# A change to a kernel

A Trainium2 kernel in Tile for eight cores. Each change is traced through the code before it is run; then its result is given, and at the end why.

## The inputs

From the reference program:

~~~python
D_MODEL = 1024
BATCH = 1
SEQ = 1024
DEPTH = 2
GRID_W = 64
CTX_LEN = 256
D_MIX = D_MODEL
HEAD_DIM = 64
A_WIDTH = D_MIX // 2
A_HEADS = A_WIDTH // HEAD_DIM
A_KV_HEADS = A_HEADS // 4
A_GROUP = A_HEADS // A_KV_HEADS
B_WIDTH = D_MIX // 4
B_GROUPS = B_WIDTH // HEAD_DIM
CHUNK = 128
C_WIDTH = D_MIX // 4
C_HEADS = C_WIDTH // HEAD_DIM
C_QK_DIM = HEAD_DIM // 2
D_FF = 256 * ((8 * D_MODEL // 3 + 255) // 256)
CONV_W = 3
Q_BLOCK = 128
ROPE_THETA = 10000.0
EPS = 1e-6
N_MOD = 6
IN_SIZES = (A_WIDTH, A_KV_HEADS * HEAD_DIM, A_KV_HEADS * HEAD_DIM,
            B_WIDTH, B_WIDTH,
            C_WIDTH, C_WIDTH, C_WIDTH)
IN_SPLITS = tuple(int(s) for s in np.cumsum(IN_SIZES)[:-1])
D_IN = int(sum(IN_SIZES))
kernel_name = "hybrid_headgroup_dit_block"
_drawn_inputs = setup_float32
def setup_float32(seed: int = 0) -> dict:
    key = jax.random.key(0)
    ks = jax.random.split(key, 26)
    nrm = lambda k, shp: jax.random.normal(k, shp, jnp.float32)
    L, D = DEPTH, D_MODEL
    return {
        "x": nrm(ks[0], (BATCH, SEQ, D)),
        "c": nrm(ks[1], (BATCH, D)),
        "ctx": nrm(ks[2], (BATCH, CTX_LEN, D)),
        "c_ctx": nrm(ks[3], (D,)),
        "w_mod": nrm(ks[4], (L, D, N_MOD * D)) * (0.5 * D ** -0.5),
        "b_mod": nrm(ks[5], (L, N_MOD * D)) * 0.01,
        "g_pre_mix": 1.0 + 0.02 * nrm(ks[6], (L, D)),
        "g_post_mix": 1.0 + 0.02 * nrm(ks[7], (L, D)),
        "w_in": nrm(ks[8], (L, D, D_IN)) * D ** -0.5,
        "gq_a": 1.0 + 0.02 * nrm(ks[9], (L, HEAD_DIM)),
        "gk_a": 1.0 + 0.02 * nrm(ks[10], (L, HEAD_DIM)),
        "gv_b": 1.0 + 0.02 * nrm(ks[11], (L, B_WIDTH)),
        "w_s": nrm(ks[12], (L, B_GROUPS, CHUNK, CHUNK)) * CHUNK ** -0.5,
        "b_s": nrm(ks[13], (L, B_GROUPS, CHUNK)) * 0.02,
        "lam_q1": nrm(ks[14], (L, C_QK_DIM)) * 0.1,
        "lam_k1": nrm(ks[15], (L, C_QK_DIM)) * 0.1,
        "lam_q2": nrm(ks[16], (L, C_QK_DIM)) * 0.1,
        "lam_k2": nrm(ks[17], (L, C_QK_DIM)) * 0.1,
        "g_sub_c": 1.0 + 0.02 * nrm(ks[18], (L, HEAD_DIM)),
        "w_out": nrm(ks[19], (L, D_MIX, D)) * D_MIX ** -0.5,
        "g_pre_ffn": 1.0 + 0.02 * nrm(ks[20], (L, D)),
        "g_post_ffn": 1.0 + 0.02 * nrm(ks[21], (L, D)),
        "w_up": nrm(ks[22], (L, D, 2 * D_FF)) * D ** -0.5,
        "w_conv": nrm(ks[23], (L, CONV_W, 2 * D_FF)) * CONV_W ** -0.5,
        "b_conv": nrm(ks[24], (L, 2 * D_FF)) * 0.02,
        "w_down": nrm(ks[25], (L, D_FF, D)) * D_FF ** -0.5,
    }
def setup_float32(seed=0):
    import zlib
    import numpy as np
    out = dict(_drawn_inputs(seed))
    spreads = {}
    factors = {'g_pre_mix': 6.336,
     'g_post_mix': 6.464,
     'gq_a': 8.0,
     'gk_a': 8.0,
     'gv_b': 8.0,
     'b_s': 8.0,
     'lam_q1': 8.0,
     'lam_k1': 6.3,
     'lam_q2': 5.409,
     'lam_k2': 3.505,
     'g_sub_c': 55.915,
     'g_pre_ffn': 5.271,
     'g_post_ffn': 7.007,
     'b_conv': 5.467}
    for name, (base, spread) in spreads.items():
        noise = np.random.default_rng([zlib.crc32(name.encode()), seed]).standard_normal(out[name].shape)
        drawn = base * np.exp(spread * noise) if base else spread * noise
        out[name] = __import__('jax').numpy.asarray(drawn.astype(out[name].dtype))
    for name, factor in factors.items():
        out[name] = (out[name] * factor).astype(out[name].dtype)
    return out
def setup_inputs():
    return {k: jnp.asarray(v).astype(jnp.bfloat16) for k, v in setup_float32(0).items()}
~~~

## The kernel

This version passes the check below. Parts that the changes do not touch are left out, as marked.

~~~python
import numpy as np
import ml_dtypes
import concourse.bass as bass
from concourse import mybir
F32 = mybir.dt.float32
BF = mybir.dt.bfloat16
H16 = mybir.dt.float16
AF = mybir.ActivationFunctionType
ALU = mybir.AluOpType
AX = mybir.AxisListType
L = 2
D = 1024
KT = 8
NX = 128
NC = 32
C0 = 130
NT = 162
NFF = 22
EPS = 1e-6
ALL8 = [list(range(8))]
# ... lines 21 to 67 left out
def _body(tc, nc, ins, outs, es, math):
# ... lines 69 to 73 left out
    wk = es.enter_context(tc.sbuf_pool(name="wk", bufs=2))
    def wtile():
        return wpool.tile([128, 4096], BF, name="wt")
# ... lines 77 to 80 left out
    def A(*args, **kw):
        i = nc.scalar.activation(*args, **kw)
        if args[2] not in (AF.Copy, AF.Square, AF.Identity):
            if fence[0] is not None:
                order(i, fence[0])
            fence[1].append(i)
        return i
    def act_set(name):
        if fence[2] == name:
            return
        i = nc.scalar.preload_act_table_set(name)
        for s in fence[1]:
            order(i, s)
        if fence[0] is not None:
            order(i, fence[0])
        fence[:] = [i, [], name]
    strict = [False, None]
    def mm(*args, **kw):
        i = nc.tensor.matmul(*args, **kw)
        if strict[0]:
            if strict[1] is not None:
                order(i, strict[1])
            strict[1] = i
        return i
# ... lines 105 to 116 left out
    LNEXP, GELU, SILU = "natural_log_exp_and_others", "gelu_apprx_tanh_and_others", "silu_and_others"
# ... lines 118 to 131 left out
    held = {}
# ... lines 133 to 136 left out
    def release(name, trigger):
        for i in held.pop(name, []):
            tc.add_manual_dep(i.ins, getattr(trigger, "ins", trigger).name,
                              mybir.DependencyInfo(mybir.DependencyClass.Sync, mybir.DependencyReason.DATA), reason="after the exchange")
# ... lines 141 to 176 left out
    def load_win(l):
        W[l]["in"] = [None] * 4
        for b in (1, 0, 3, 2):
            hold = None if l > 0 else ("mod" if b != 2 else "k0")
            wv = wtile()[:].rearrange("p (k f) -> p k f", k=8)
            ld(hold, out=wv, in_=ins["w_in"][l][:, b * 512:b * 512 + 512].rearrange("(k p) f -> p k f", p=128))
            W[l]["in"][b] = wv
            if l == 0 and b == 1:
                ld("mod", out=rope[:].rearrange("p a b -> p (a b)"),
                   in_=rtab[bass.ds(pid, 1), :, :].rearrange("o p f -> (o p) f"))
    def load_rest(l):
        W[l]["out"] = []
        for b in range(2):
            wv = (act.tile([128, 4096], BF, name="gt16") if b else wk.tile([128, 4096], BF, name="xa", bufs=1))[:].rearrange("p (k f) -> p k f", k=8)
            ld("kc%d" % l, out=wv, in_=ins["w_out"][l][:, b * 512:b * 512 + 512].rearrange("(k p) f -> p k f", p=128))
            W[l]["out"].append(wv)
        W[l]["up"] = []
        W[l]["dn"] = []
        for gi in range(11):
            wv = wtile()[:].rearrange("p (k s f) -> p k s f", k=8, s=2)
            for s in range(2):
                c = s * 2816 + gi * 256
                ld("kc%d" % l, out=wv[:, :, s, :], in_=ins["w_up"][l][:, c:c + 256].rearrange("(k p) f -> p k f", p=128))
            W[l]["up"].append(wv)
            if gi % 2 == 1 or gi == 10:
                b = gi // 2
                nk = 4 if b < 5 else 2
                w2v = wtile()[:, 0:nk * 1024].rearrange("p (k f) -> p k f", k=nk)
                ld("kc%d" % l, out=w2v, in_=ins["w_down"][l][b * 512:b * 512 + nk * 128, :].rearrange("(k p) f -> p k f", p=128))
                W[l]["dn"].append(w2v)
# ... lines 207 to 217 left out
    def gather(dst, src, pattern="R p f -> S p R f", **kw):
        with tc.collective(replica_groups=ALL8, shared_outs=[dst], sems=1) as cc:
            (recv,) = cc.sems
            cc.remote_dma_broadcast_einops(dst, src, remote_sem=recv, repeat=pattern, **kw)
            cc.wait_inc(recv, 16, acquire=[dst])
            return cc.last_trigger
    def psum(stack, name, bufs):
        return stack.enter_context(tc.psum_pool(name=name, bufs=bufs, reuse_waits="tile"))
    import contextlib
    st = contextlib.ExitStack()
    pM = psum(es, "pM", 2)
    pS = psum(es, "pS", 1)
    pp = psum(st, "pp", 5)
    def one(shape=None, dt=F32):
        return pp.tile(shape or [128, 512], dt, name="one")
    hT = act.tile([128, KT, NT], H16, name="hT")
    hL = act.tile([128, KT, NT], H16, name="hL")
    yT = act.tile([128, KT, NT], H16, name="yT")
    ksa = act.tile([128, 160], H16, name="ksa")
    ksc = act.tile([128, 2, 2, 160], H16, name="ksc")
    vsrc = act.tile([128, 390], H16, name="vsrc")
    vcs = act.tile([32, 390], H16, name="vcs")
    MS = 64.0
    kala = act.tile([128, 8, 2, 160], H16, name="kala")
    kalc = act.tile([128, 8, 8, 160], H16, name="kalc")
# ... lines 243 to 245 left out
    qc = act.tile([128, 8, NT], H16, name="qc")
# ... lines 247 to 272 left out
    msw = float(np.full(2, MS, np.float16).view(np.float32)[0])
    def fill(ap, v, after=None):
        i = nc.gpsimd.memset(ap.bitcast(F32), v)
        if after is not None:
            order(i, after)
# ... lines 278 to 283 left out
    def small(shape=None, dt=F32):
        return pS.tile(shape or [128, 512], dt, name="ms")
    def cols(dst, src, w, act=False):
        ps = one([128, 1024], BF)
# ... lines 288 to 294 left out
    cT = act.tile([128, KT, 128], F32, name="vall")
    sq0 = wk.tile([128, KT, NT], BF, name="sq", bufs=1)
    sq0c = act.tile([128, KT, 128], BF, name="c_tok")
    for src in (x_tok, c_tok):
        ps = one([128, 8, 128], BF)
        for k in range(KT):
            tr(ps[:, k, :], src[:, 128 * k:128 * k + 128], ident)
        if src is x_tok:
            nc.vector.tensor_copy(xT[:, :, 0:NX], ps[:])
            A(sq0[:, :, 0:NX], ps[:], AF.Square)
        else:
            nc.vector.tensor_copy(xT[:, :, C0:NT], ps[:, :, bass.ds(quarter * 32, 32)])
            A(sq0[:, :, NX:NT], xT[:, :, NX:NT], AF.Square)
# ... lines 308 to 311 left out
    nc.vector.tensor_reduce(mod0[:].rearrange("p a b -> p (a b)"), ms0[:].rearrange("p r f -> p f r"), axis=AX.X, op=ALU.add)
# ... lines 313 to 325 left out
    def late_mod_steps(ps):
        for i in range(80):
            mm(ps[:, 4 * i:4 * i + 4], wm[1 + i // 32][:, 128 * (i % 32):128 * (i % 32) + 128], scv, start=True, stop=True)
            yield
    def late_mod(ps):
        nc.vector.tensor_reduce(mp1[:].rearrange("p (i v) -> p i v", v=2), ps[:, 0:320].rearrange("p (i u v) -> p i v u", u=2, v=2), axis=AX.X, op=ALU.add)
        ms1 = wk.tile([128, 8, 160], F32, name="lt", bufs=1)
        gather(ms1[:], mp1[:])
        return ms1
    def late_mod2(ms1):
        order(nc.vector.tensor_reduce(mod1[:].rearrange("p a b -> p (a b)"), ms1[:].rearrange("p r f -> p f r"), axis=AX.X, op=ALU.add), lastm[0])
        nc.vector.tensor_tensor(mod1[:], mod1[:], vbm[:, 16:96].unsqueeze(2).broadcast_to([128, 80, 2]), op=ALU.add)
        make_gains(0, [1, 2, 3])
        make_gains(1, [0, 1, 2, 3])
    def bcol(v, k0, k1, i, w):
        return v[:, k0:k1, i:i + 1].broadcast_to([128, k1 - k0, w])
    def rstd_of(ps_ap, shape, name):
        r = wk.tile(shape, F32, name=name, bufs=1)
        rv = r[:]
        A(rv, ps_ap, AF.Ln, bias=epst[:])
        A(rv, rv, AF.Exp, scale=-0.5)
        return r
    def colsum(sq, n):
        ps = one()
        for k in range(KT):
            mm(ps[:, 0:n], ones_k, sq[:, k, 0:n], start=(k == 0), stop=(k == KT - 1))
# ... lines 352 to 355 left out
    lastp, lastm, lastc = [None], [None], [None]
    def prestat(src, n, sq=None, name="rs"):
        if sq is None:
            sq = wk.tile([128, KT, NT], BF, name="sq", bufs=1)
            p = None
            for e, k0, k1 in EP:
                i = A(sq[:, k0:k1, 0:n], src[:, k0:k1, 0:n], AF.Square)
# ... lines 363 to 366 left out
    def prenorm(src, n, segs, G, B, dst, sq=None, r=None, pool=False, after=None):
        f = wk.tile([128, KT, NT], F32, name="xa" if pool else "lt", bufs=1)
        if r is None:
            r = prestat(src, n, sq)
        for k0, k1 in HV:
            for a0, a1, v in segs:
                o = (nc.gpsimd if pool else nc.vector).tensor_tensor(f[:, k0:k1, a0:a1], src[:, k0:k1, a0:a1], bcol(G, k0, k1, v, a1 - a0), op=ALU.mult)
                if after is not None:
                    order(o, after)
        for e, k0, k1 in ((nc.gpsimd, 0, 8),) if pool else EP:
# ... lines 377 to 379 left out
            for a0, a1, v in segs:
                lastp[0] = e.tensor_tensor(dst(k0, k1, a0, a1), f[:, k0:k1, a0:a1], bcol(B, k0, k1, v, a1 - a0), op=ALU.add)
        return f
    def lowpart(f, segs, B, hi, lo):
        t = f
        for e, k0, k1 in EV:
            e.tensor_tensor(t[:, k0:k1], f[:, k0:k1], hi[:, k0:k1], op=ALU.subtract)
            for a0, a1, v in segs:
                e.tensor_tensor(lo[:, k0:k1, a0:a1], t[:, k0:k1, a0:a1], bcol(B, k0, k1, v, a1 - a0), op=ALU.add)
    def postnorm(acc, n, segs, G, dst=None):
        sq = wk.tile([128, KT, NT], BF, name="sq", bufs=1)
        f = wk.tile([128, KT, NT], F32, name="xa", bufs=1)
        for b in range(3):
            w = min(3, 8 - 3 * b)
            ab = acc[b][:, 0:w, 0:n]
            A(sq[:, 3 * b:3 * b + w, 0:n], ab, AF.Square)
        r = rstd_of(colsum(sq, n)[:, 0:n], [128, n], "rs")
        for b in range(3):
            w = min(3, 8 - 3 * b)
            for a0, a1, v in segs:
                nc.vector.tensor_tensor(f[:, 3 * b:3 * b + w, a0:a1], acc[b][:, 0:w, a0:a1], bcol(G, 3 * b, 3 * b + w, v, a1 - a0), op=ALU.mult)
        p = None
        for e, k0, k1 in EP:
# ... lines 403 to 405 left out
            p = e.tensor_tensor((dst or xT)[:, k0:k1, 0:n], xT[:, k0:k1, 0:n], f[:, k0:k1, 0:n], op=ALU.add)
    def view3(t):
        return t[:, 0:3 * NT].rearrange("p (a n) -> p a n", a=3)
    SX, SXC = [(0, NX, 0)], [(0, C0, 0), (C0, NT, 1)]
    rtb = cst.tile([128, 4, NT], F32, name="rtb")
    wsT = cst.tile([128, L, 4, 128], BF, name="wsT")
    wsTc = cst.tile([128, 4, 32], BF, name="wsTc")
# ... lines 413 to 417 left out
    g64 = cst.tile([64, 4], BF, name="g64")
    vg = cst.tile([128, 2, 4], F32, name="vg")
    ps = one([128, 1024], BF)
    tr(ps[0:64, 0:4], gqk[:], ident[0:4, 0:4])
    nc.vector.tensor_copy(g64[:], ps[0:64, 0:4])
    ps = one()
    for i in range(2):
        mm(ps[:, 4 * i:4 * i + 4], consts[0:64, 4 + i, :], g64[:], start=True, stop=True)
    nc.vector.tensor_copy(vg[:], ps[:, 0:8].rearrange("p (a b) -> p a b", a=2))
    def make_rtb(l, i):
        for j in range(2):
            o = nc.gpsimd.tensor_scalar(rtb[:, 2 * i + j], rope[:, j], vg[:, j, 2 * i + l:2 * i + l + 1], None, op0=ALU.mult)
            order(o, lastp[0] if l == 0 else lastc[0])
    def late_prep():
# ... lines 432 to 434 left out
        for l in range(L):
            ps = one([128, 8, 128], BF)
            for g in range(4):
                tr(ps[:, g, :], ws_raw[:, 4 * l + g, :], ident)
            A(wsT[:, l], ps[:, 0:4, :], AF.Copy)
        ps = one()
        for i in range(4):
            mm(ps[:, 128 * i:128 * i + 128], consts[0:8, 7 + i, :], bs8[:], start=True, stop=True)
        A(bsb[:].rearrange("p l a q -> p (l a q)"), ps[:], AF.Copy)
        nc.vector.tensor_copy(wsTc[:], wsT[:, 0, :, bass.ds(quarter * 32, 32)])
        nc.vector.tensor_copy(bsbc[:], bsb[:, 0, :, bass.ds(quarter * 32, 32)])
    for l in range(L):
        last = l == L - 1
        win = W[l]["in"]
        wcol = lambda k, c, n: win[c // 512][:, k, c % 512:c % 512 + n]
        nq_ = NX if last else NT
# ... lines 451 to 453 left out
        act_set(LNEXP)
        B0 = modv(l, 0)
        f = prenorm(xT, NT, SXC, gvec[:, l, 0], B0, lambda k0, k1, a0, a1: hT[:, k0:k1, a0:a1], sq=sq0 if l == 0 else None)
        if l == 0:
            make_rtb(0, 1)
            make_rtb(0, 0)
            A(cT[:], psc[:], AF.Copy)
            for k0, k1 in HV:
                A(sq0c[:, k0:k1], cT[:, k0:k1], AF.Square)
        if l > 0:
            nc.gpsimd.memset(qa[64:65], 0.0)
            nc.gpsimd.memset(qc[96:97], 0.0)
        gu = act.tile([128, 2, NT], F32, name="gu")
        def proj(cols_, n, srcs, mid=None):
            pv = view3(one())
            for i, cc_ in enumerate(cols_):
                for si, src in enumerate(srcs):
                    for k in range(KT):
                        mm(pv[:, i, 0:n], cc_(k), src[:, k, 0:n], start=(i == 0 and si == 0 and k == 0),
                           stop=(si == len(srcs) - 1 and k == KT - 1), skip_group_check=True)
# ... lines 474 to 476 left out
        def rope_a1(pv, m, n):
            b16 = wk.tile([128, 2, NT], H16, name="rb")
            sq = wk.tile([128, 2, NT], BF, name="hsq")
            A(b16[:, 0:m, 0:n], pv, AF.Copy)
            A(sq[:, 0:m, 0:n], pv, AF.Square)
            return b16, sq
        def rope_a2(pv, b16, sq, m, n, cs, sn, dsts):
            pr = view3(one())[:, 0:m, 0:n]
            mm(pr, permA, b16[:, 0:m, 0:n], start=True, stop=True)
            pm = view3(one())[:, 0:m, 0:n]
            mm(pm, blk64, sq[:, 0:m, 0:n], start=True, stop=True)
            r = wk.tile([128, 2, NT], F32, name="hr")[:, 0:m, 0:n]
            A(r, pm, AF.Ln, bias=epst[:])
            A(r, r, AF.Exp, scale=-0.5)
            t1 = wk.tile([128, 2, NT], F32, name="t1")[:, 0:m, 0:n]
            t2 = wk.tile([128, 2, NT], F32, name="t2")[:, 0:m, 0:n]
# ... lines 493 to 495 left out
            for p0, p1, a0, a1, d in dsts:
                nc.vector.tensor_tensor(d, t1[p0:p1, :, a0:a1], r[p0:p1, :, a0:a1], op=ALU.mult)
        def rope_c1(pv, n):
            f32 = wk.tile([128, 2, NT], F32, name="qn", bufs=1)[:, :, 0:n]
            A(f32, pv, AF.Copy)
            return f32
        def rope_c2(pv, f32, n, dsts):
            pr = view3(one())[:, 0:2, 0:n]
            mm(pr, permC32[:], f32, start=True, stop=True)
            t1 = wk.tile([128, 2, NT], F32, name="t1")[:, :, 0:n]
            t2 = wk.tile([128, 2, NT], F32, name="t2")[:, :, 0:n]
            nc.vector.tensor_tensor(t1, pv, rope[:, 2, 0:n].unsqueeze(1).broadcast_to([128, 2, n]), op=ALU.mult)
            nc.vector.tensor_tensor(t2, pr, rope[:, 3, 0:n].unsqueeze(1).broadcast_to([128, 2, n]), op=ALU.mult)
            nc.gpsimd.tensor_tensor(t1, t1, t2, op=ALU.add)
            for a0, a1, hi, lo in dsts:
                A(hi, t1[:, :, a0:a1], AF.Copy)
                lastc[0] = nc.gpsimd.tensor_tensor(lo, t1[:, :, a0:a1], hi, op=ALU.subtract)
        def tcol(c):
            return lambda k: wcol(k, c, 128)
        AHEAD = 2
        XK = [("x", r) for r in range(8)]
        CK = [("c", j) for j in range(2)]
        def kstat(kind, h, kt):
            if kind == "a":
                return kala[:, kt[1], h, 0:128] if kt[0] == "x" else kcca[:, h, kt[1], :]
            return kalc[:, kt[1], h, 0:128] if kt[0] == "x" else kccc[:, h, kt[1], :]
        def vmov(kt, h):
            t = vall[:, kt[1]] if kt[0] == "x" else vcall[:, kt[1]]
            return t[:, 65 * h:65 * h + 65]
        def maxima(*args):
            for _ in max_steps(*args):
                pass
        def max_steps(kind, gi, nq, off, withx, na=2, bank=None, defer=None):
            chunks = [(0, 3), (3, 6), (6, 8)]
            qt, kt_, row = (qa, kala, 64) if kind == "a" else (qc, kalc, 96)
# ... lines 531 to 537 stand in the diff
                    hk = gi if kind == "a" else hq
                    mm(dst, qt[:, hq, off:off + nq], kt_[:, ch[0]:ch[1], hk, :], start=True, stop=True)
                def direct():
                    for i in range(nd):
                        for ci, ch in enumerate(chunks):
                            n = (ch[1] - ch[0]) * 160
                            b = pM.tile([128, 512], F32, name="mt")
                            score(b[:, 0:n], i, ch)
                            lastm[0] = nc.vector.tensor_reduce(mx[:, i, ci:ci + 1], b[:, 0:n], axis=AX.X, op=ALU.max)
                            yield
                def copied():
                    for i in range(na):
                        for ci, ch in enumerate(chunks):
                            n = (ch[1] - ch[0]) * 160
                            b = bank()
# ... lines 553 to 559 stand in the diff
                            next(g_)
# ... lines 561 to 571 stand in the diff
                for i in range(4):
                    hq = 4 * gi + i if kind == "a" else 2 * i + gi
                    hk = gi if kind == "a" else hq
                    mm(b[32 * i:32 * i + 32, 0:256], qt[:, hq, off:off + nq], kt_[:, :, hk, 128:160], start=True, stop=True,
                       tile_position=(0, 32 * i), skip_group_check=True)
                yield
                nm = wk.tile([128, 4], BF, name="nm")
                nc.vector.tensor_reduce(nm[:, 0:1], b[:, 0:256], axis=AX.X, op=ALU.max, negate=True)
                mcols = [nm[:, 0:1]]
            def finish():
                b = pS.tile([128, 512], F32, name="ms")
                for i, mc in enumerate(mcols):
                    mm(b[:, 128 * i:128 * i + 128], mc.broadcast_to([128, 128]), ident, start=True, stop=True)
                bv = b[:, 0:4 * nq].rearrange("p (h q) -> p h q", h=4)
                dst = qa[:, 4 * gi:4 * gi + 4, off:off + nq] if kind == "a" else qc[:, :, off:off + nq].rearrange("p (g j) q -> p j g q", j=2)[:, gi]
                turn(A(dst[row:row + 1], bv[row:row + 1], AF.Copy, scale=1.0 / MS))
            if defer is None:
                finish()
            else:
                defer(finish)
        def scores(job, t0):
            kind, gi, nq, off, kts = job[0:5]
            b = pE.tile([128, 2, 512], F32, name="et")
            bv = b[:, :, 0:4 * nq].rearrange("p t (h q) -> p t h q", h=4)
            for t in range(2):
                if kind == "a":
                    mm(bv[:, t], kstat("a", gi, kts[t0 + t]), qa[:, 4 * gi:4 * gi + 4, off:off + nq], start=True, stop=True)
                else:
                    for g in range(4):
                        mm(bv[:, t, g], kstat("c", 2 * g + gi, kts[t0 + t]), qc[:, 2 * g + gi, off:off + nq], start=True, stop=True)
            return bv
        def expo(job, bv):
            nq = job[2]
            pt = wk.tile([128, 2, 4, nq], BF, name="pt%d" % nq, bufs=3)
            turn(A(pt[:], bv, AF.Exp, scale=0.125 if job[0] == "a" else 32.0 ** -0.5))
            return pt
        def values(job, acc, t0, pt):
            kind, gi, nq, off, kts = job[0:5]
            av = acc[0:nq, 0:260].rearrange("p (h e) -> p h e", e=65)
            for t in range(2):
                for i in range(4):
                    kt = kts[t0 + t]
                    mm(av[:, i, :], pt[:, t, i, :], vmov(kt, gi if kind == "a" else 2 + 2 * gi + i // 2),
                       start=(t0 == 0 and t == 0 and i == 0), stop=(t0 + t == len(kts) - 1), skip_group_check=True)
        def normalise(job, acc, end, defer):
            kind, gi, nq, off, kts = job[0:5]
# ... lines 618 to 620 left out
            else:
                accs = wk.tile([128, 260], F32, name="accs")
                turn(A(accs[0:nq], acc[0:nq, 0:260], AF.Copy))
            av = accs[0:nq, 0:260].rearrange("p (h e) -> p h e", e=65)
            if kind == "a":
                rl = wk.tile([128, 4], F32, name="rl")
                y = wk.tile([128, 4, 64], H16, name="yA")
                nc.vector.reciprocal(rl[0:nq], av[:, :, 64])
                e.tensor_tensor(y[0:nq], av[:, :, 0:64], rl[0:nq].unsqueeze(2).broadcast_to([nq, 4, 64]), op=ALU.mult)
                nt_, ydst = 2, yT[:, 2 * gi:2 * gi + 2, off:off + nq]
            else:
                rc = wk.tile([128, 2, 2], F32, name="rc")
                o = wk.tile([128, 2, 64], F32, name="oc")
                o2 = wk.tile([128, 2, 64], F32, name="oc2")
# ... lines 635 to 640 left out
                ss = wk.tile([128, 2], F32, name="ss2")
                for h in range(2):
                    A(o2[0:nq, h], o[0:nq, h], AF.Square, accum_out=ss[0:nq, h:h + 1])
                e.tensor_tensor(o[0:nq], o[0:nq], gs[0:nq, l].unsqueeze(1).broadcast_to([nq, 2, 64]), op=ALU.mult)
                A(ss[0:nq], ss[0:nq], AF.Ln, scale=1.0 / 64, bias=epst[0:nq])
                A(ss[0:nq], ss[0:nq], AF.Exp, scale=-0.5)
                y = wk.tile([128, 2, 64], H16, name="yC")
                e.tensor_tensor(y[0:nq], o[0:nq], ss[0:nq].unsqueeze(2).broadcast_to([nq, 2, 64]), op=ALU.mult)
                nt_, ydst = 1, yT[:, 6 + gi:7 + gi, off:off + nq]
# ... lines 650 to 653 left out
                    ps = pS.tile([128, 8, 128], H16, name="ms")
# ... lines 655 to 659 left out
            else:
                defer(finish)
        jA = (NX, 0, True)
        strict[:] = [True, None]
        ka = proj([tcol(512)], NT, (hT,))
        ka1 = rope_a1(ka, 1, NT)
        if not last:
            rc_ = prestat(cT, 128, sq0c, "rsc")
        def ka_end():
            rope_a2(ka, *ka1, 1, NT, rtb[:, 2], rtb[:, 3],
                    [(0, 128, 0, NX, ksa[:, 0:128].unsqueeze(1)), (0, 128, C0, NT, ksa[:, 128:160].unsqueeze(1))])
            trig = gather(kala[0:64], ksa[:], "R (v p) t -> S p R v t", sizes=dict(v=2))
            release("k%d" % l, trig)
            return trig
        def qa_end(half, pv, b16, sq):
            qh = qa[0:64, 4 * half:4 * half + 4, 0:nq_].rearrange("p (i v) q -> p v i q", v=2)
            rope_a2(pv, b16, sq, 2, nq_, rtb[:, 0], rtb[:, 1], [(0, 64, 0, nq_, qh[:, 0]), (64, 128, 0, nq_, qh[:, 1])])
        ktrig = ka_end()
        q0 = proj([tcol(0), tcol(128)], nq_, (hT,))
        q01 = rope_a1(q0, 2, nq_)
        lowpart(f, SXC, B0, hT, hL)
        if not last:
            hc = act.tile([128, KT, 128], H16, name="ws_raw")
            prenorm(cT, 128, [(0, 128, 1)], gvec[:, l, 0], B0, lambda k0, k1, a0, a1: hc[:, k0:k1, a0:a1], r=rc_, pool=True, after=ktrig)
        q1 = proj([tcol(256), tcol(384)], nq_, (hT,), lambda: qa_end(0, q0, *q01))
        q11 = rope_a1(q1, 2, nq_)
        if l == 0:
            late_prep()
        kcd = kalc[:].rearrange("p r (g j) t -> p r g (j t)", j=2)
# ... lines 689 to 729 stand in the diff
                mm(qcp[:, i, 0:nq_], wcol(k, 1280 + 128 * i, 128), (hT, hL)[si][:, k, 0:nq_], start=(j == 0), stop=(j % 16 == 15), skip_group_check=True)
# ... lines 731 to 786 stand in the diff
        st.close()
        def gate_rest(defer):
            for n_, ((gv, ssq), (src, n, off, wmov, bias)) in enumerate(zip(gvs, gates)):
                A(ssq[:], ssq[:], AF.Ln, scale=1.0 / 256, bias=epst[:])
                A(ssq[:], ssq[:], AF.Exp, scale=-0.5)
                vn = wk.tile([128, 256], H16, name="vn")
                nc.vector.scalar_tensor_tensor(vn[:], gv[:], ssq[:], gvb[:, l], op0=ALU.mult, op1=ALU.mult)
                def finish(vn=vn, n=n, off=off, wmov=wmov, bias=bias):
                    mx_ = small()
                    mxv = mx_[:, 0:2 * n].rearrange("p (a n) -> p a n", a=2)
                    for g in range(4):
                        o = (g % 2) * 64
                        mm(mxv[o:o + 64, g // 2, :], vn[:, 64 * g:64 * g + 64], wmov[:, g, :], start=True, stop=True)
                    tt = wk.tile([128, 2, n], F32, name="gt%d" % n, bufs=1)
                    nc.vector.tensor_tensor(tt[:], mxv, bias, op=ALU.add)
                    nc.gpsimd.tensor_tensor(yT[:, 4:6, off:off + n], tt[:], gu[:, :, off:off + n], op=ALU.mult)
                defer(3 + 2 * n_, finish)
        def lambdas():
            lp = wk.tile([128, 2, L, 32], F32, name="lp", bufs=1)
            order(nc.gpsimd.tensor_tensor(lp[:, 0], lamv[:, 0], lamv[:, 1], op=ALU.mult), lastc[0])
            nc.gpsimd.tensor_tensor(lp[:, 1], lamv[:, 2], lamv[:, 3], op=ALU.mult)
            lsum = cst.tile([128, 2, L], F32, name="lsum")
            order(nc.vector.tensor_reduce(lsum[:], lp[:], axis=AX.X, op=ALU.add), lastm[0])
            A(lsum[:], lsum[:], AF.Exp)
            for ll in range(L):
                li = 0.8 - 0.6 * math.exp(-0.3 * ll)
                nc.vector.scalar_tensor_tensor(neglam[:, ll:ll + 1], lsum[:, 1, ll:ll + 1], -li, lsum[:, 0, ll:ll + 1],
                                               op0=ALU.add, op1=ALU.subtract)
                nc.gpsimd.tensor_scalar(gs[:, ll], gsb[:, ll], 1.0 - li, None, op0=ALU.mult)
        st = contextlib.ExitStack()
        pE = psum(st, "pE%d" % l, 2)
        pA = psum(st, "pA%d" % l, 1)
        X = lambda k, g: (k, g, NX, 0, tuple(XK + CK), True)
        Cx = lambda k, g: (k, g, NC, C0, tuple(CK), False)
        a0, a1, c0, c1 = X("a", 0), X("a", 1), X("c", 0), X("c", 1)
        if last:
            jobs, mjobs = [a0, a1, c0, c1], [c0, c1]
# ... lines 824 to 838 stand in the diff
        def m_stream():
            for m in mjobs:
# ... lines 841 to 852 stand in the diff
            j, t0, pt = waiting.pop(0)
            if t0 == 0:
                accs_of[j] = pA.tile([128, 512], F32, name="ac")
            values(j, accs_of[j], t0, pt)
            if t0 + 2 >= len(j[4]):
                normalise(j, accs_of.pop(j), j is jobs[-1], lambda what: defer(3 if j[0] == "a" else 6, what))
        for j in jobs:
            for t0 in range(0, len(j[4]), 2):
                if t0 == 0:
                    while j not in mdone:
# ... lines 863 to 881 stand in the diff
        strict[0] = False
        st.close()
        st = contextlib.ExitStack()
        pp = psum(st, "pc%d" % l, 1)
        pz = psum(st, "pz%d" % l, 4)
        banks3 = lambda: [pM.tile([128, 512], F32, name="mt"), pM.tile([128, 512], F32, name="mt"), small()]
        n = NX if last else NT
        segs = SX if last else SXC
        wo = W[l]["out"]
        acc3 = banks3()
        accv3 = [view3(a) for a in acc3]
        if True:
            for i, k in enumerate((4, 5, 0, 1, 2, 3, 6, 7)):
                for m in range(8):
                    mm(accv3[m // 3][:, m % 3, 0:n], wo[m // 4][:, k, 128 * (m % 4):128 * (m % 4) + 128], yT[:, k, 0:n],
                       start=(i == 0 and m % 3 == 0), stop=(i == 7), skip_group_check=True)
        postnorm(accv3, n, segs, gvec[:, l, 2])
        H = 2 if last else 4
        nh = n + 2
        h2 = act.tile([128, KT, NT + 2], H16, name="x_tok")
        prenorm(xT, n, segs, gvec[:, l, 1], modv(l, 3),
                lambda k0, k1, a0, a1: h2[:, k0:k1, a0 + 1:a1 + 1])
        act_set(SILU)
        hs = act.tile([128, KT, H], H16, name="hs%d" % l)
        hal = act.tile([128, 10, KT * H], H16, name="hal%d" % l)
        nc.gpsimd.memset(hal[:, 0], 0.0)
        nc.gpsimd.memset(hal[:, 9], 0.0)
        for i, c_ in enumerate((1, 128, 131, 162)[:H]):
# ... lines 910 to 912 left out
        for i, c_ in enumerate((129, 0, 163, 130)[:H]):
            slot = pid + 2 if i % 2 == 0 else pid
            nc.vector.tensor_copy(h2[:, :, c_:c_ + 1], hv[:, bass.ds(slot, 1), :, i:i + 1].rearrange("p o k h -> p (o k) h"))
        gT = act.tile([128, NFF, NT], H16, name="gt16")
        acc3 = banks3()
        accv3 = [view3(a) for a in acc3]
        def down(i, ms=range(8)):
            wd = W[l]["dn"][i // 4]
            for m in ms:
                mm(accv3[m // 3][:, m % 3, 0:n], wd[:, i % 4, 128 * m:128 * m + 128], gT[:, i, 0:n],
                                 start=(i == 0 and m % 3 == 0), stop=(i == NFF - 1), skip_group_check=True)
        LAG = 3
        done = 0
        for ft in range(NFF):
            b = pz.tile([128, 2, NT + 2], F32, name="zt")
            wu = W[l]["up"][ft // 2]
            for s in range(2):
                for k in range(KT):
                    mm(b[:, s, 0:nh], wu[:, k, s, (ft % 2) * 128:(ft % 2) * 128 + 128], h2[:, k, 0:nh],
                                     start=(s == 0 and k == 0), stop=(k == KT - 1), skip_group_check=True)
            ys = []
            for s in range(2):
                z = b[:, s, 0:nh]
                ci = 44 * l + 22 * s + ft
                wv_ = lambda j: vwc[:].rearrange("p a b -> p (a b)")[:, 132 * l + 44 * j + 22 * s + ft:132 * l + 44 * j + 22 * s + ft + 1]
                y = wk.tile([128, NT], F32, name=("t1", "hr")[s])
                A(y[:, 0:n], z[:, 1:1 + n], AF.Identity, bias=vbc[:, ci:ci + 1], scale=wv_(1))
                nc.vector.scalar_tensor_tensor(y[:, 0:n], z[:, 0:n], wv_(0), y[:, 0:n], op0=ALU.mult, op1=ALU.add)
                y2 = wk.tile([128, NT], F32 if s == 0 else H16, name=("t2", "hsq")[s])
                nc.vector.scalar_tensor_tensor(y2[:, 0:n], z[:, 2:2 + n], wv_(2), y[:, 0:n], op0=ALU.mult, op1=ALU.add)
                ys.append(y2)
            sg = wk.tile([128, NT], H16, name="rb")
            A(sg[:, 0:n], ys[0][:, 0:n], AF.Silu)
# ... lines 946 to 954 left out
        act_set(LNEXP)
        xo = None if not last else act.tile([128, KT, 128], BF, name="c_tok")
        postnorm(accv3, n, segs, gvec[:, l, 3], xo)
        if not last:
            st.close()
    ot = act.tile([128, D], BF, name="x_tok")
    ps = one([128, 8, 128], BF)
# ... lines 962 to 966 left out
    oalls = [wtile()[:].rearrange("p (r f) -> p r f", r=8) for _ in range(2)]
    with tc.collective(replica_groups=ALL8, shared_outs=oalls, sems=2) as cc:
        for i in range(2):
            cc.remote_dma_broadcast_einops(oalls[i], ot[:, 512 * i:512 * i + 512], remote_sem=cc.sems[i], repeat="R p f -> S p R f")
        for i in range(2):
            cc.wait_inc(cc.sems[i], 16, acquire=[oalls[i]])
# ... lines 973 to 975 left out
~~~

## The check

Each version is built for the chip and then run in the instruction-level simulator with its race detector on. The run must end, and the outputs must be finite and agree with the reference within bounds. A version can fail by a data race, a semaphore race, a deadlock, NaN or inf, wrong values, a read of memory that it has not written, or a refusal by the build. The simulator fills memory that was never written with NaN and refuses most reads of bytes that still belong to an earlier tile. Tile gives a tile its slot at its first write; tiles of one tag take their slots in the order in which the code first writes them, while other ready work may be reordered; a deadlock over slots is found when the kernel is built. The race detector takes semaphore waits and drains, with what follows from them, as order. Queue order serves between TensorE's matmuls and transposes, except in the row-tile case below; on another engine it does not order a compute instruction's write after an earlier compute instruction's read, whatever the distance. It also counts as data races, when nothing orders them, two engines on one PSUM bank and 32-partition quadrant, reads included; two matmuls from different row tiles of one tiling mode into one bank and quadrant; and two Pool instructions in which different Q7 cores both read or both write the same 16 partitions, the cores being counted from each operand's start partition. A wait on an engine's compute instruction covers its earlier compute instructions. Most reads of SBUF or PSUM bytes last written under another tensor's name are refused, padding included.

## Change 1, to the kernel above

~~~diff
--- before.py
+++ after.py
@@ -531,7 +531,8 @@
             if withx:
                 nd = 4 - na
                 mx = wk.tile([128, nd, 3], F32, name="mx%d" % nd)
-                mc_ = wk.tile([128, 2, 1280], BF, name="mc", bufs=1)[:, 0:na]
+                if na:
+                    mc_ = wk.tile([128, 2, 1280], BF, name="mc", bufs=1)[:, 0:na]
                 nm = wk.tile([128, 4], BF, name="nm")
                 def score(dst, i, ch):
                     hq = 4 * gi + i if kind == "a" else 2 * i + gi
@@ -553,7 +554,7 @@
                             score(b[:, 0:n], nd + i, ch)
                             turn(A(mc_[:, i, 160 * ch[0]:160 * ch[1]], b[:, 0:n], AF.Copy))
                             yield
-                gens = [direct(), copied()] if nd else [copied()]
+                gens = [direct(), copied()] if na else [direct()]
                 while gens:
                     for g_ in list(gens):
                         try:
@@ -561,11 +562,11 @@
                             yield
                         except StopIteration:
                             gens.remove(g_)
-                for w in (640, 320, 160):
+                for w in (640, 320, 160) if na else ():
                     nc.vector.tensor_tensor(mc_[:, :, 0:w], mc_[:, :, 0:w], mc_[:, :, w:2 * w], op=ALU.max)
-                if nd:
-                    nc.vector.tensor_reduce(nm[:, 0:nd], mx[:], axis=AX.X, op=ALU.max, negate=True)
-                lastm[0] = nc.vector.tensor_reduce(nm[:, nd:4], mc_[:, :, 0:160], axis=AX.X, op=ALU.max, negate=True)
+                lastm[0] = nc.vector.tensor_reduce(nm[:, 0:nd], mx[:], axis=AX.X, op=ALU.max, negate=True)
+                if na:
+                    lastm[0] = nc.vector.tensor_reduce(nm[:, nd:4], mc_[:, :, 0:160], axis=AX.X, op=ALU.max, negate=True)
                 mcols = [nm[:, i:i + 1] for i in range(4)]
             else:
                 b = pM.tile([128, 512], F32, name="mt")
@@ -689,41 +690,65 @@
         qhl = wk.tile([128, 2, 2, NT], H16, name="qhl", bufs=1)
         gates = [(hT, 128, 0, wsT[:, l], bsb[:, l])] + ([] if last else [(hc, 32, C0, wsTc[:], bsbc[:])])
         ups = {}
-        kc = view3(one())
-        for j in range(32):
-            i, si, k = j // 16, j // 8 % 2, j % 8
-            mm(kc[:, i, 0:NT], wcol(k, 1536 + 128 * i, 128), (hT, hL)[si][:, k, 0:NT], start=(j == 0), stop=(j % 16 == 15), skip_group_check=True)
-            if j == 7:
-                qa_end(1, q1, *q11)
-        kc = kc[:, 0:2, 0:NT]
-        kc1 = rope_c1(kc, NT)
-        for (a0, n, dst) in ((0, 128, vsrc), (C0, 32, vcs)):
-            ps = one()
-            for (c, w, o) in ((640, 128, 0), (1792, 256, 128)):
-                for k in range(KT):
-                    mm(ps[0:n, o:o + w], hT[:, k, a0:a0 + n], wcol(k, c, w), start=(k == 0), stop=(k == KT - 1))
-            if n == 128:
-                rope_c2(kc, kc1, NT, [(0, NX, ksc[:, 0, :, 0:128], ksc[:, 1, :, 0:128]), (C0, NT, ksc[:, 0, :, 128:160], ksc[:, 1, :, 128:160])])
-            A(dst[:].rearrange("p (h e) -> p h e", e=65)[:, :, 0:64],
-              ps[0:n, 0:384].rearrange("p (h e) -> p h e", e=64), AF.Copy)
         vall = act.tile([128, 8, 390], H16, name="vall")
         vcall = act.tile([128, 2, 390], H16, name="vcall")
-        load_rest(l)
-        if not last:
-            load_win(l + 1)
-        with tc.collective(replica_groups=ALL8, shared_outs=[vall[:], vcall[:], kalc[0:96]], sems=3) as cc:
-            s1, s2, s3 = cc.sems
-            cc.remote_dma_broadcast_einops(vall[:], vsrc[:], remote_sem=s1, repeat="R p f -> S p R f")
-            for j in range(2):
-                cc.remote_dma_broadcast_einops(vcall[:, j, :], vcs[16 * j:16 * j + 16, :], remote_sem=s2, repeat="R i f -> S (R i) f")
-            for i, u in enumerate((0, 0, 1)):
-                cc.remote_dma_broadcast_einops(kcd[32 * i:32 * i + 32], ksc[:, u].rearrange("p j t -> p (j t)"), remote_sem=s3,
-                                               repeat="R (g p) f -> S p R g f", sizes=dict(g=4))
-            release("kc%d" % l, cc.last_trigger)
-            cc.wait_inc(s1, 16, acquire=[vall[:]])
-            cc.wait_inc(s2, 32, acquire=[vcall[:]])
-            cc.wait_inc(s3, 48, acquire=[kalc[0:96]])
+        slot = [0]
+        later = []
+        def defer(d, what):
+            later.append((slot[0] + d, what))
+        def run_due(all_=False):
+            for it in sorted((x for x in later if all_ or x[0] <= slot[0]), key=lambda x: x[0]):
+                later.remove(it)
+                it[1]()
         def others():
+            kc = view3(one())
+            for j in range(32):
+                i, si, k = j // 16, j // 8 % 2, j % 8
+                mm(kc[:, i, 0:NT], wcol(k, 1536 + 128 * i, 128), (hT, hL)[si][:, k, 0:NT], start=(j == 0), stop=(j % 16 == 15), skip_group_check=True)
+                yield
+                if j == 7:
+                    qa_end(1, q1, *q11)
+            kc = kc[:, 0:2, 0:NT]
+            kc1 = rope_c1(kc, NT)
+            for (a0, n, dst) in ((0, 128, vsrc), (C0, 32, vcs)):
+                ps = one()
+                for (c, w, o) in ((640, 128, 0), (1792, 256, 128)):
+                    for k in range(KT):
+                        mm(ps[0:n, o:o + w], hT[:, k, a0:a0 + n], wcol(k, c, w), start=(k == 0), stop=(k == KT - 1))
+                        yield
+                if n == 128:
+                    rope_c2(kc, kc1, NT, [(0, NX, ksc[:, 0, :, 0:128], ksc[:, 1, :, 0:128]), (C0, NT, ksc[:, 0, :, 128:160], ksc[:, 1, :, 128:160])])
+                A(dst[:].rearrange("p (h e) -> p h e", e=65)[:, :, 0:64],
+                  ps[0:n, 0:384].rearrange("p (h e) -> p h e", e=64), AF.Copy)
+            load_rest(l)
+            if not last:
+                load_win(l + 1)
+            with tc.collective(replica_groups=ALL8, shared_outs=[vall[:], vcall[:], kalc[0:96]], sems=3) as cc:
+                s1, s2, s3 = cc.sems
+                cc.remote_dma_broadcast_einops(vall[:], vsrc[:], remote_sem=s1, repeat="R p f -> S p R f")
+                for j in range(2):
+                    cc.remote_dma_broadcast_einops(vcall[:, j, :], vcs[16 * j:16 * j + 16, :], remote_sem=s2, repeat="R i f -> S (R i) f")
+                for i, u in enumerate((0, 0, 1)):
+                    cc.remote_dma_broadcast_einops(kcd[32 * i:32 * i + 32], ksc[:, u].rearrange("p j t -> p (j t)"), remote_sem=s3,
+                                                   repeat="R (g p) f -> S p R g f", sizes=dict(g=4))
+                release("kc%d" % l, cc.last_trigger)
+                cc.wait_inc(s1, 16, acquire=[vall[:]])
+                cc.wait_inc(s2, 32, acquire=[vcall[:]])
+                cc.wait_inc(s3, 48, acquire=[kalc[0:96]])
+            ub = view3(one())
+            for i in range(2):
+                for k in range(KT):
+                    mm(ub[:, i, 0:nq_], wcol(k, 768 + 128 * i, 128), hT[:, k, 0:nq_], start=(i == 0 and k == 0), stop=(k == KT - 1), skip_group_check=True)
+                    yield
+            ups["u"] = ub[:, 0:2, 0:nq_]
+            ups["v"] = []
+            for src, n, off, wmov, bias in gates:
+                ps = one()
+                for k in range(KT):
+                    mm(ps[:, 0:256], src[:, k, 0:128], wcol(k, 1024, 256), start=(k == 0), stop=(k == KT - 1))
+                    yield
+                ups["v"].append(ps)
+            gelus()
             qcp = view3(one())
             for j in range(32):
                 i, si, k = j // 16, j // 8 % 2, j % 8
@@ -731,56 +756,49 @@
                 yield
             qcp = qcp[:, 0:2, 0:nq_]
             qc1 = rope_c1(qcp, nq_)
-            ub = view3(one())
-            for i in range(2):
-                for k in range(KT):
-                    mm(ub[:, i, 0:nq_], wcol(k, 768 + 128 * i, 128), hT[:, k, 0:nq_], start=(i == 0 and k == 0), stop=(k == KT - 1), skip_group_check=True)
-                    yield
-            ups["u"] = ub[:, 0:2, 0:nq_]
+            yield
             rope_c2(qcp, qc1, nq_, [(0, nq_, qhl[:, 0, :, 0:nq_], qhl[:, 1, :, 0:nq_])])
-            ups["v"] = []
-            for src, n, off, wmov, bias in gates:
-                ps = one()
-                for k in range(KT):
-                    mm(ps[:, 0:256], src[:, k, 0:128], wcol(k, 1024, 256), start=(k == 0), stop=(k == KT - 1))
-                    yield
-                ups["v"].append(ps)
+            for g in range(4):
+                for i, u in enumerate((0, 1, 0)):
+                    if i == 1:
+                        A(qc[32 * i:32 * i + 32, 2 * g:2 * g + 2, 0:nq_], qhl[32 * g:32 * g + 32, u, :, 0:nq_], AF.Copy)
+                    else:
+                        nc.gpsimd.tensor_copy(qc[32 * i:32 * i + 32, 2 * g:2 * g + 2, 0:nq_], qhl[32 * g:32 * g + 32, u, :, 0:nq_])
+            if not last:
+                for r in range(8):
+                    fill(kalc[96:128, r].rearrange("p a t -> p (a t)"), msw, lastc[0])
+            if l == 0:
+                psl = one()
+                yield from late_mod_steps(psl)
+                ups["ms1"] = late_mod(psl)
+        def gelus():
+            act_set(GELU)
+            A(gu[:, :, 0:nq_], ups["u"], AF.Gelu_apprx_tanh)
+            for i, ps in enumerate(ups["v"]):
+                gv = wk.tile([128, 256], F32, name="gv%d" % i, bufs=1)
+                A(gv[:], ps[:, 0:256], AF.Gelu_apprx_tanh)
+                ssq = wk.tile([128, 1], F32, name="ssq")
+                junk = wk.tile([128, 256], BF, name="junk", bufs=1)
+                A(junk[:], gv[:], AF.Square, accum_out=ssq[:])
+                gvs.append((gv, ssq))
+            act_set(LNEXP)
+        gvs = []
         fill_ = others()
-        for ci, _ in enumerate(max_steps("a", 0, *jA, 2, one)):
-            for _ in range(6 if ci < 11 else 200):
+        for _ in range(24 if last else 32):
+            next(fill_)
+        for _ in max_steps("a", 0, *jA, 2, one, lambda what: defer(3, what)):
+            for _ in range(7):
                 next(fill_, None)
-        act_set(GELU)
-        A(gu[:, :, 0:nq_], ups["u"], AF.Gelu_apprx_tanh)
-        gvs = []
-        for i, ps in enumerate(ups["v"]):
-            gv = wk.tile([128, 256], F32, name="gv%d" % i, bufs=1)
-            A(gv[:], ps[:, 0:256], AF.Gelu_apprx_tanh)
-            ssq = wk.tile([128, 1], F32, name="ssq")
-            junk = wk.tile([128, 256], BF, name="junk", bufs=1)
-            A(junk[:], gv[:], AF.Square, accum_out=ssq[:])
-            gvs.append((gv, ssq))
-        act_set(LNEXP)
         for j in range(2):
             nc.vector.tensor_copy(kcca[:, :, j, :].rearrange("p v (r i) -> p v r i", i=16),
                                   kala[:, :, :, 128 + 16 * j:144 + 16 * j].rearrange("p r v i -> p v r i"))
-        for g in range(4):
-            for i, u in enumerate((0, 1, 0)):
-                if i == 1:
-                    A(qc[32 * i:32 * i + 32, 2 * g:2 * g + 2, 0:nq_], qhl[32 * g:32 * g + 32, u, :, 0:nq_], AF.Copy)
-                else:
-                    nc.gpsimd.tensor_copy(qc[32 * i:32 * i + 32, 2 * g:2 * g + 2, 0:nq_], qhl[32 * g:32 * g + 32, u, :, 0:nq_])
-        if not last:
-            for r in range(8):
-                fill(kalc[96:128, r].rearrange("p a t -> p (a t)"), msw, lastc[0])
-        if l == 0:
-            psl = small()
-            lm = late_mod_steps(psl)
-        for ci, _ in enumerate(max_steps("a", 1, *jA, 2, one)):
-            if l == 0:
-                for _ in range(8 if ci < 11 else 100):
-                    next(lm, None)
-            if l == 0 and ci == 11:
-                ms1 = late_mod(psl)
+        for _ in max_steps("a", 1, *jA, 2, one, lambda what: defer(2, what)):
+            for _ in range(6 if last else 12):
+                next(fill_, None)
+            slot[0] += 1
+            run_due()
+        for _ in fill_:
+            pass
         for j in range(2):
             nc.vector.tensor_copy(kccc[:, :, j, :].rearrange("p a (r i) -> p a r i", i=16),
                                   kalc[:, :, :, 128 + 16 * j:144 + 16 * j].rearrange("p r a i -> p a r i"))
@@ -824,15 +842,7 @@
         else:
             da0, da1, dc0, dc1 = Cx("a", 0), Cx("a", 1), Cx("c", 0), Cx("c", 1)
             jobs, mjobs = [a0, a1, da0, da1, c0, dc0, dc1, c1], [c0, da0, da1, c1, dc0, dc1]
-        slot = [0]
-        later = []
         rows_ = {}
-        def defer(d, what):
-            later.append((slot[0] + d, what))
-        def run_due(all_=False):
-            for it in sorted((x for x in later if all_ or x[0] <= slot[0]), key=lambda x: x[0]):
-                later.remove(it)
-                it[1]()
         def row_of(m):
             if m in rows_:
                 rows_.pop(m)()
@@ -841,12 +851,19 @@
                 def put(what, m=m):
                     rows_[m] = what
                     defer(2, lambda: row_of(m))
-                for _ in max_steps(*m[0:4], m[5], 1, lambda: pM.tile([128, 512], F32, name="mt"), put):
+                for _ in max_steps(*m[0:4], m[5], 0, None, put):
                     yield
                 mdone.append(m)
         mdone = [a0, a1]
         ms_ = m_stream()
         waiting = []
+        base = slot[0]
+        pulled = [0.0]
+        def pull(n):
+            pulled[0] += n
+            while pulled[0] >= 1:
+                pulled[0] -= 1
+                next(ms_, None)
         accs_of = {}
         gate_rest(defer)
         def retire():
@@ -863,19 +880,19 @@
                         next(ms_, None)
                     row_of(j)
                 bv = scores(j, t0)
+                pull(1)
                 if len(waiting) == 2:
                     retire()
                 waiting.append((j, t0, expo(j, bv)))
-                for _ in range(3):
-                    next(ms_, None)
+                pull(1.4)
                 slot[0] += 1
                 run_due()
-                if l == 0 and slot[0] == 5:
+                if l == 0 and slot[0] == base + 5:
                     lambdas()
                     make_rtb(1, 1)
                     make_rtb(1, 0)
-                if l == 0 and slot[0] == 12:
-                    late_mod2(ms1)
+                if l == 0 and slot[0] == base + 14:
+                    late_mod2(ups["ms1"])
         retire()
         run_due(True)
         retire()
~~~

### Trace

**Step 1, the hunks.**
- 1: `mc_` is made only `if na:`; the `mx%d` tag follows nd = 4 - na, as before.
- 2: `gens` becomes `[direct(), copied()] if na else [direct()]`.
- 3: the tree over `mc_` and the second reduce run only with na; `nm[:, 0:nd]` is always reduced; `lastm` is set twice.
- 4: `slot`, `later`, `defer`, `run_due` move up. The kc and v projections, `load_rest`, `load_win` and the three-semaphore collective move into `others()`. u and v now precede q of kind c.
- 5: `gelus()`, the qc copies, the kalc fill and the late modulation move into `others()`. `psl` goes from pS to `one()`. The "a" maxima defer their finish.
- 6: the duplicate `slot`/`defer` definitions go.
- 7: m_stream uses na=0, and `base` and `pull` are added.
- 8: pacing is `pull(1)` and `pull(1.4)`; the triggers move to `base + 5` and `base + 14`, with `ups["ms1"]`.

**Step 2, na = 0.** nd = 4, `mx` is [128,4,3], and direct() yields 4×3 = 12 times. `copied` is never called, so the unset `mc_` and `bank=None` are never touched. `nm[:, 0:4]` is fully written by one reduce over 4×3 maxima. With na = 2, `nm[:, 0:2]` comes from `mx` and `nm[:, 2:4]` from `mc_`. All columns read by `mcols` are written. The mx4 row is 48 bytes against mx3's 36, so the growth is small.

**Step 3, does each generator value exist when used?** `gelus` and `gvs` are bound before the first `next(fill_)`, and `q1`, `q11`, `kcd` and `hc` before that. In `others()`, a0, n, ps, kc and cc are now local; the later a0 = X("a", 0) is a separate name. Layer 0 yields: kc 32, v 16+16, u 16, gates 16, qcp 32, one more, late 80. The lead-in takes 32, the first maxima 12×7 = 84: 64 reach the end of the gates, `gelus()` runs, and 20 go to qcp. The second maxima offer 144 for the remaining 12+1+80, so `ups["ms1"]` is set. In the last layer: 24, then 84 (8+32+16+8, then 20 of qcp), then 72 for 13. `for _ in fill_: pass` drains any rest before the kccc copies and `gate_rest`.

**Step 4, is qa ready for the maxima?** Heads 0-3 come from `qa_end(0, ...)` inside the q1 projection. Heads 4-7 come from `qa_end(1, ...)`, run when the generator resumes after j = 7, its ninth call; both lead-ins are longer. The second maxima therefore read written heads.

**Step 5, can the five "one" banks run out under the strict matmul chain?** At qa_end(1): q1, kc, pr, pm make 4. During the vsrc projection: kc, ps, a copied() bank, and pr in rope_c2 make 4. At the gates: ub, v0, v1 and a copied() bank make 4, freed by `gelus()`, which follows the last gate with no new tile. Then qcp, pr and a copied() bank make 3; psl and a copied() bank make 2. Every holder is released by an instruction traced before a sixth bank is wanted.

**Step 6, the deferred finishes.** The first maxima end at slot 0 and defer to 3, which falls inside the second maxima's loop. The second end at slot 12 and defer to 14. `base` = 12, and slot 14 is reached after the second job iteration. Job a0 needs row 64 of heads 0-3, already traced; a1 starts at iteration 6, after its finish. Finish tiles use pS, which psl no longer holds. The finish of the first maxima writes heads 0-3 while the second maxima read heads 4-7. The da maxima read columns from C0, so neither sees the new row values.

**Step 7, nm with two slots.** Steps pulled reach about 2, 4, 7, 9, 12, 14, 16 after iterations 1 to 7. Step 13 writes c0's nm in iteration 6 (slot 17, due 19), step 14 da0's, step 15 da1's in iteration 7, before c0's finish is traced at the end of iteration 7. So da1's reduce waits for c0's finish. Does anything ahead of that finish in the matmul chain need da1's reduce? c1's scores need pM: da1's bank holds one slot, but da0's is free after step 14, and c1's own reduces to `mx` recycle it. Those reduces are ready work and may pass the blocked one. The values and a0's normalise use pA and pS. The finish is reached. The old pace of three steps per slot had the same three-way overlap, with more c1 steps before the finish. No cycle.

**Step 8, do jobs find their maxima?** `while j not in mdone` pulls directly, and every job is in mjobs or in the initial mdone. `row_of(j)` forces a pending finish; the later deferred call finds the key popped.

**Step 9, activation tables.** `act_set(GELU)` now falls among the score copies, which are AF.Copy and lie outside the fence. Earlier Ln and Exp are in `fence[1]`, and later ones follow `act_set(LNEXP)`. All edges run forward. `turn` is left out of the print.

**Step 10, the exchange.** vsrc, vcs and ksc are written in `others()` before the collective. The scores ahead of it need only the kala gather, which does not depend on it, so no core waits on another in a circle. vall shares its tag with cT, whose readers (the Squares into `sq0c`, `prenorm`) are still traced earlier. kalc rows 96-127 lie outside `kalc[0:96]`. Their fill, ordered after `lastc[0]`, precedes the kccc copies. The wt loads still precede the reads of win for q, u and v in program order; the wt slot count is unseen.

**Step 11, Pool neighbours and tags.** The Pool copies of qhl now follow the subtraction in rope_c2 more closely. Copies and subtraction lie in the same sequence as before, with the Pool write of qhl and the Pool reads both on one tile, so dependence tracking is unchanged by the move. qn (one slot) is released by kc's rope_c2 before qcp's rope_c1. The lt tile of ms1 lives to `base + 14`, and no prenorm falls between.

**Step 12, end triggers.** Layer 0 has 4×5 + 4×1 = 24 iterations, so 14 is reached before postnorm needs `gvec[:, 0, 2]`. `lambdas()` at 5 precedes c0, which starts at iteration 13. Banks then: pE 4, pA 1, pM 2, pS 1, eight in all.

**Step 13, weighing.** No fault was found. The riskiest place is the third nm tile while c0's finish is pending; it closes because `lastm[0] = nc.vector.tensor_reduce(mx[:, i, ci:ci + 1], ...)` keeps recycling a pM bank. The forecast is a pass, with the unseen `turn` and the wt ring as residual risk.

Verdict before the run: it passes the check (chance of passing: 80 in 100).

### Result

The version passed the check.

## Why change 1 passed

A near version deadlocked:

~~~text
concourse.bass_interp.DeadlockException: Deadlock detected!
Tile ms_834 (needed by I-835, InstMatmult from kernel.py::99) is waiting for a slot of tag 'ms' (without tag= or offset=, a tile's tag is its name) of pool 'pS' (bufs=1); all of that tag's slots are held by ms_807.
Tile wt_605 (needed by I-606, InstDMACopy from kernel.py::134) is waiting for a slot of tag 'wt' (without tag= or offset=, a tile's tag is its name) of pool 'wring' (bufs=7); all of that tag's slots are held by wt_164, wt_166, wt_168, wt_594, wt_597, wt_600, wt_602.
If the tiles on a line above must be live at the same time, raise bufs= for their tag or give some of them another tag.
[cut]
~~~

From that version to this one:

~~~diff
--- before.py
+++ after.py
@@ -769,5 +769,5 @@
                     fill(kalc[96:128, r].rearrange("p a t -> p (a t)"), msw, lastc[0])
             if l == 0:
-                psl = small()
+                psl = one()
                 yield from late_mod_steps(psl)
                 ups["ms1"] = late_mod(psl)
~~~

The risky place is the bank of `psl`, which stays live while `late_mod_steps` yields 80 times. In layer 0, 116 `next` calls precede the second "a" maxima. Calls 117 to 129 finish `qcp` and the bare yield. After the third step (call 152), 23 late matmuls have been issued and `slot[0]` is 3, so `run_due()` traces the first maxima's `finish`, which takes an `ms` tile from `pS`, `bufs=1`.

With `psl = small()`, `psl` holds that only slot until `late_mod` reads it, after all 80 matmuls (eighth step). `mm` runs under `strict`, so the other 57 late matmuls are ordered behind `finish`'s matmuls, which need the slot: a cycle. The message fits: `ms_834`, needed by a matmul, waits for `ms_807`. These are the tiles of `finish` and of `psl`, since moving `psl` out of `pS`, the only line that differs, removes the deadlock. The `wt_605` line is likely a consequence, loads waiting behind readers that never run.

`psl = one()` takes the bank from the pool of five, where few tiles are live, and `pS` stays free for `finish`. The rule is the message's one-slot tag plus the code's strict chain.

Before the change `psl = small()` was safe: neither "a" maxima deferred its finish. The first ended before `psl` existed, and the second came after `late_mod` at `ci == 11`.

On a chip. No chip run of this version is shown, and a pass in the simulator leaves that open.

The trace in hindsight. The forecast was right. Step 6 decided it with "Finish tiles use pS, which psl no longer holds", and step 5 showed that the five "one" banks have room for it. The clause was not followed to its cycle, and step 13 named the third nm tile as the riskiest place, though the near run points to the psl bank. The recounted calls (116 before the second maxima, 93 left of 144 offered) and the 24 iterations all hold, and so do the pull counts 2, 4, 7, 9, 14, 16; the fifth, given as about 12, is 11. The pass settles the nm overlap of step 7. Step 9 noted that `turn` is left out and step 10 that the wt slot count is unseen; the build shows no deadlock there.

To carry over. When finishes are deferred into a loop that also drives a generator, check that no tile the generator keeps across yields holds the only slot of the tag that a finish takes, above all where a strict matmul chain orders the generator's later matmuls behind it.
